# A change to a kernel

A Trainium2 kernel in raw Bass. Each change is traced through the code before it is run; then its result is given, and at the end why.

## The inputs

From the reference program:

~~~python
D_MODEL = 1024
BATCH = 1
SEQ = 512
DEPTH = 1
CHUNK = 64
EPS = 1e-6
FFN_DIM = 2816
GLA_HEADS = 4
GLA_DK = D_MODEL // 2
GLA_DV = D_MODEL
GLA_HK = GLA_DK // GLA_HEADS
GLA_HV = GLA_DV // GLA_HEADS
GLA_GK_RANK = 16
GLA_GATE_NORM = 16.0
SSM_D_INNER = 2 * D_MODEL
SSM_HEADDIM = 64
SSM_HEADS = SSM_D_INNER // SSM_HEADDIM
SSM_GROUPS = 8
SSM_HPG = SSM_HEADS // SSM_GROUPS
SSM_DSTATE = 128
SSM_CONV = 4
SSM_CONV_DIM = SSM_D_INNER + 2 * SSM_GROUPS * SSM_DSTATE
ATT_HEADS = 16
ATT_HD = D_MODEL // ATT_HEADS
ATT_W = ATT_HEADS * ATT_HD
ATT_LEFT_CHUNKS = 8
ATT_MAX_REL = 256
N_BRANCH = 3
IN_SIZES = (GLA_DK, GLA_DK, GLA_DV, GLA_DV, GLA_GK_RANK, SSM_D_INNER, SSM_CONV_DIM, SSM_HEADS, ATT_W, ATT_W, ATT_W, N_BRANCH * D_MODEL)
N_IN = sum(IN_SIZES)
kernel_name = 'hybrid_gla_ssd_chunkattn_macaron'
F32 = jnp.float32
~~~

The reference program's inputs, by name, type and shape:

~~~text
x: float32 [1, 512, 1024]
ffn1_norm: float32 [1, 1024]
ffn1_w_gate: float32 [1, 1024, 2816]
ffn1_w_up: float32 [1, 1024, 2816]
ffn1_w_down: float32 [1, 2816, 1024]
mix_norm: float32 [1, 1024]
w_in: float32 [1, 1024, 15408]
gla_w_gk: float32 [1, 16, 512]
gla_b_gk: float32 [1, 512]
gla_norm: float32 [1, 256]
ssm_conv_w: float32 [1, 4, 4096]
ssm_conv_b: float32 [1, 4096]
ssm_dt_bias: float32 [1, 32]
ssm_A_log: float32 [1, 32]
ssm_D: float32 [1, 32]
ssm_norm: float32 [1, 2048]
attn_rel_bias: float32 [1, 513, 16]
gate_bias: float32 [1, 3072]
w_branch_gla: float32 [1, 1024, 1024]
w_branch_ssm: float32 [1, 2048, 1024]
w_branch_attn: float32 [1, 1024, 1024]
w_out: float32 [1, 1024, 1024]
ffn2_norm: float32 [1, 1024]
ffn2_w_gate: float32 [1, 1024, 2816]
ffn2_w_up: float32 [1, 1024, 2816]
ffn2_w_down: float32 [1, 2816, 1024]
final_norm: float32 [1024]
~~~

## The kernel

This version passes the check below. Parts that the changes do not touch are left out, as marked.

~~~python
from contextlib import ExitStack
import numpy as np
import concourse.bass as bass
from concourse import mybir
F32 = mybir.dt.float32
F32R = mybir.dt.float32r
ALU = mybir.AluOpType
ACT = mybir.ActivationFunctionType
P = 128
T = 512
D = 1024
KT = D // P
FFN = 2816
FT = FFN // P
TT = T // P
CH = 64
NCH = T // CH
HG = 4
NG = 8
HPG = 4
HS = NG * HPG
NQ = 4
EPS = 1e-6
# ... lines 24 to 71 left out
    def read(self):
        return self.turn + 2
# ... lines 74 to 91 stand in the diff
        "gla_a_done": 1, "gla_kt_turned": 1, "gla_u_done": 2, "gla_o_done": 1, "gla_turned": 1,
        "att_s": 2, "att_s_mid": 2, "att_turned": 4, "att_pv": 2,
# ... lines 94 to 96 left out
def after(name, r, j=0):
    return PER[name] * (r + 1) + j + 1
def last(name, r):
    return PER[name] * (r + 1) + PER[name] if not isinstance(r, int) or r >= 0 else PER[name]
def build(nc, a, out):
    ctx = ExitStack()
    with ctx:
        def sb(name, shape, dt=F32, stack=None):
            return (stack or ctx).enter_context(nc.sbuf_tensor(name, shape, dt))
# ... lines 106 to 114 left out
        SH = sb("SH", [P, 2 * NG, T], F32R)
# ... lines 116 to 121 left out
        ones = sb("ones", [P, P])
        after_s = sb("after_s", [P, P])
# ... lines 124 to 129 stand in the diff
        SC = sb("SC", [P, 32, HS])
        gconv = sb("gconv", [P, 20])
        ggrp = sb("ggrp", [P, 6])
        gsc = sb("gsc", [P, 32, HPG])
# ... lines 134 to 143 left out
        MSH = sb("MSH", [P, 2 * T], F32R, early)
# ... lines 145 to 163 left out
        XT = sb("XT", [P, 2, T], F32, w)
        BT = sb("BT", [P, T], F32, w)
        CT = sb("CT", [P, T], F32, w)
        CV = sb("CV", [P, 2, T], F32, w)
# ... lines 168 to 173 left out
        XDT = sb("XDT", [P, TT, 256], F32, w)
        XTE = sb("XTE", [P, TT, 256], F32, w)
# ... lines 176 to 178 left out
        XD = sb("XD", [P, TT, 256], F32, w)
        BK = sb("BK", [P, TT, P], F32, w)
        prep = ExitStack()
        MSL = sb("MSL", [P, 2 * T], F32R, prep)
        prep.close()
        M = sb("M", [P, TT, HPG, CH], F32, w)
# ... lines 185 to 187 left out
        Y = sb("Y", [P, TT, 256], F32, w)
        ssm_dump = sb("ssm_dump", [P, 256], F32, w)
        ss4 = sb("ss4", [P, TT], F32, w)
# ... lines 191 to 202 left out
        GO = sb("GO", [P, TT, 256], F32, w)
# ... lines 204 to 222 left out
        AQ, AK = [None, None], [None, None]
# ... lines 224 to 229 left out
        PT = sb("PT", [P, 2, 2 * T], F32, w)
# ... lines 231 to 241 left out
        G = ctx.enter_context(nc.psum_tensor("G", [P, 3, T], F32))
        I01 = ctx.enter_context(nc.psum_tensor("I01", [P, 2 * T], F32))
        I2 = ctx.enter_context(nc.psum_tensor("I2", [P, T], F32))
        I34 = ctx.enter_context(nc.psum_tensor("I34", [P, 2 * T], F32))
        sems = {}
# ... lines 247 to 266 left out
        dt_act, dt_dve, dt_pe, dt_pool = sem("dt_act"), sem("dt_dve"), sem("dt_pe"), sem("dt_pool")
# ... lines 268 to 274 left out
        def inc(ins, name):
            return ins.then_inc(sems[name], 1)
        HID0, GATE0, RES0 = 2, 1, 2
        def update(c):
            bank, k = c % 2, c // 2 % 2
            return (I01, I34)[c // 4][:, bank * T + k * 256:bank * T + (k + 1) * 256]
        def bc(ap, n):
# ... lines 282 to 287 stand in the diff
            if col < 2 * T:
                return (I01, I34)[e][:, col:col + width]
# ... lines 290 to 292 left out
        def _(sp):
# ... lines 294 to 304 left out
            sp.wait_ge(consts, N_CONSTS)
# ... lines 306 to 316 left out
        def _(pool):
# ... lines 318 to 320 left out
            def link(ins):
                step[0] += 1
                ins.then_inc(consts, 1)
# ... lines 324 to 329 stand in the diff
                                         pattern=[[-1, P]], channel_multiplier=1))
            link(nc.gpsimd.affine_select(out=after_s[:], in_=ones[:], compare_op=ALU.is_gt, fill=0.0, base=0,
                                         pattern=[[-1, P]], channel_multiplier=1))
            link(nc.gpsimd.memset(after_s[CH:P, 0:CH], 0.0))
            link(nc.gpsimd.tensor_copy(after_r[:], after_s[:]))
            link(nc.gpsimd.affine_select(out=upto_t[:], in_=ones[:], compare_op=ALU.is_ge, fill=0.0, base=0,
                                         pattern=[[1, P]], channel_multiplier=-1))
            link(nc.gpsimd.memset(upto_t[0:CH, CH:P], 0.0))
            link(nc.gpsimd.tensor_copy(causal[0:CH, :], upto_t[0:CH, 0:CH]))
            link(nc.gpsimd.tensor_copy(causal[CH:P, :], upto_t[CH:P, CH:P]))
            assert step[0] == N_CONSTS
            def norm(k):
# ... lines 342 to 359 stand in the diff
                pool.wait_ge(sems["gla_var"], after("gla_var", hd))
                inc(nc.gpsimd.tensor_tensor(rstd4[:], var4[:], minus_half[:], ALU.pow), "gla_rstd")
            def ffn(f):
# ... lines 363 to 366 left out
                with pool.Fori(0, FT // 3) as i:
                    for t in range(3):
                        tile(3 * i + t + 1, (t + 1) % 3)
            def da_split():
                da = SC[:, 0:4, :].rearrange("p j h -> p (j h)")
                pool.wait_ge(dt_dve, DA_READY)
                nc.gpsimd.tensor_copy(DAH[:], da).then_inc(dt_pool, 1)
                pool.wait_ge(dt_pool, 1)
                nc.gpsimd.tensor_copy(SC[:, 24:28, :].rearrange("p j h -> p (j h)"),
                                      DAH[:].bitcast(F32)).then_inc(dt_pool, 1)
                nc.gpsimd.tensor_tensor(SC[:, 28:32, :].rearrange("p j h -> p (j h)"), da, DAH[:].bitcast(F32),
                                        ALU.subtract).then_inc(dt_pool, 1)
            for m in range(POOL_SQUARES):
# ... lines 380 to 382 left out
                dst = sq_pool if m else acc_pool
                nc.gpsimd.tensor_tensor(dst[:], h[:, m, :], h[:, m, :], ALU.mult).then_inc(pool_squared, 1)
                if m:
                    pool.wait_ge(pool_squared, 2 * m)
                    nc.gpsimd.tensor_tensor(acc_pool[:], acc_pool[:], sq_pool[:], ALU.add).then_inc(pool_squared, 1)
# ... lines 388 to 396 left out
            for m in range(KT):
                pool.wait_ge(uh_ready, 16 + m + 1)
# ... lines 399 to 407 stand in the diff
            nc.gpsimd.memset(RM[:].rearrange("p (c t) -> p c t", t=CH)[:, :, 0:1], 0.0).then_inc(gk_pool, 1)
# ... lines 409 to 419 left out
        def _(pe):
            for name, k in ROUND["tensor"].items():
                pe.sem_inc(sems[name], k)
            mm = nc.tensor.matmul
# ... lines 424 to 433 left out
            def fm(dst, n, RH, RL):
                need_slab(n)
                blocks(dst, n, 0, KT, RH, RL, True, True).then_inc(slab_done, 1)
# ... lines 437 to 456 left out
            def tm_tile(n, wn, j, thirds=range(3)):
# ... lines 458 to 460 left out
                dst = G[:, (wn + j // 2).slot, (j % 2) * 256:(j % 2 + 1) * 256]
# ... lines 462 to 473 left out
            def norm_total(k):
                pe.wait_ge(acc_updated, RES0 + 8 * k + 8)
                if k == 0:
                    pe.wait_ge(consts, N_CONSTS)
# ... lines 478 to 515 left out
            def half(c):
                return slice(CH * (c % 2), CH * (c % 2) + CH)
# ... lines 518 to 523 left out
            def dt_sums():
                pe.wait_ge(dt_dve, DA_READY)
                da = SC[:, 0:4, :].rearrange("p j h -> p (j h)")
                mm(I01[:, T:T + 128], upto_t[:], da, start=True, stop=True)
                mm(I01[:, T + 128:T + 256], after_s[:], da, start=True, stop=True)
                for c in range(NCH):
                    dst = I2[:, 32 * (c // 2):32 * (c // 2) + 32] if c % 2 else \
# ... lines 531 to 533 left out
            def ssm_turn(g):
                pe.wait_ge(sems["conv_done"], last("conv_done", g))
                pe.wait_ge(sems["ssm_lo"], last("ssm_lo", g - 1))
# ... lines 537 to 544 left out
                pe.wait_ge(sems["da_hi_masked"], last("da_hi_masked", g))
                pe.wait_ge(sems["da_lo_masked"], last("da_lo_masked", g))
                pe.wait_ge(sems["ssm_y"], after("ssm_y", g - 1, 0))
                for s in range(2):
                    dst = I34[:, s * T:(s + 1) * T]
                    mm(dst, after_r[:], MSH[:, s * T:(s + 1) * T], start=True, stop=False)
                    ins = mm(dst, after_r[:], MSL[:, s * T:(s + 1) * T], start=False, stop=True)
                inc(ins, "seg_done")
            def ssm_cb_u(g):
                pe.wait_ge(sems["b_copied"], after("b_copied", g))
                for c in range(NCH):
                    ins = mm(I2[half(c), (c // 2) * CH:(c // 2 + 1) * CH], BT[:, c * CH:(c + 1) * CH],
# ... lines 557 to 562 stand in the diff
                             start=True, stop=True)
                inc(ins, "u_done")
                pe.wait_ge(sems["decay_exp"], after("decay_exp", g))
                for c in range(4, 7):
                    ins = mm(update(c), BK[half(c), c // 2, :], XTE[half(c), c // 2, :],
# ... lines 568 to 578 stand in the diff
                pe.wait_ge(sems["ssm_chain"], last("ssm_chain", g))
                for c in range(NCH):
                    ins = mm(I34[half(c), (c // 2) * 256:(c // 2 + 1) * 256], CT[:, c * CH:(c + 1) * CH],
# ... lines 582 to 588 stand in the diff
                                                  src[:, j, f * P:(f + 1) * P], ident[:])
                inc(ins, done)
# ... lines 591 to 645 left out
            pe.wait_ge(dt_act, 6)
            SSM_KINDS = ("fm", "fm", "fm", "fm", "tm")
# ... lines 648 to 654 stand in the diff
            ssm_turn(g)
            ssm_cb_u(g)
            output_half(n + 1, wn + 1, 0)
            ssm_inter(g)
# ... lines 659 to 665 stand in the diff
            pe.wait_ge(lr_ready, 1)
            pe.wait_ge(wgk_split, 2)
            for hd in range(HG):
                dst = (I01[:, 0:T], I01[:, T:], I34[:, 0:T], I34[:, T:])[hd]
                ins = mm(dst, WGK[:, hd * P:(hd + 1) * P], LR[:], start=True, stop=True)
# ... lines 671 to 673 left out
            with pe.Fori(0, 2) as i:
# ... lines 675 to 690 left out
            def gla_u(hd):
# ... lines 692 to 694 left out
                pe.wait_ge(sems["gla_o_ready"], last("gla_o_ready", hd - 1))
# ... lines 696 to 703 left out
            def gla_o(hd):
# ... lines 705 to 711 left out
                for c in range(NCH):
                    j, s = c // 2, half(c)
                    ins = mm(I01[s, j * 256:(j + 1) * 256], GA[s, j, :], GV[s, j, :], start=False, stop=True,
# ... lines 715 to 717 left out
            project(At(N_GLA), At(W_GLA), GLA_KINDS, {})
            pe.wait_ge(gk_dve, GK_EVICTED)
# ... lines 720 to 726 stand in the diff
                    for t in range(4):
                        bank_read(At(W_ATT + 6 * q + t))
# ... lines 729 to 731 left out
                for e, i in ((1, 1), (0, 3), (1, 3), (0, 2), (1, 2), (0, 1), (1, 0), (0, 0)):
                    s = half(e)
# ... lines 734 to 753 left out
            def att_pv(q, f):
# ... lines 755 to 759 left out
                for b in range(TT):
                    for e in range(2):
                        src = PT2[:, e, :] if b == 2 else PT[:, e, PT_OFF[b]:PT_OFF[b] + (TT - b) * P]
# ... lines 763 to 781 left out
                        j, third = divmod(k - 24, 3)
                        tm_tile(n, wn, j, (third,))
# ... lines 784 to 790 stand in the diff
            BRANCH = ((NH, NL), (GH, GL), (NH, NL), (AH, AL))
            def merge2_part(kind, n, wn):
# ... lines 793 to 827 left out
        def _(act):
# ... lines 829 to 834 left out
            A = nc.scalar.activation
            def hi(n):
                if isinstance(n.value, int) and n.value >= N_SLABS:
                    return
                act.wait_ge(slab_landed[n.slot], 16 * n.turn + 16)
                if n.k >= RING:
                    act.wait_ge(slab_done, n.value - RING + 1)
                nc.scalar.copy(WH[:, n.slot, :], RAW[:, n.slot, :]).then_inc(split_hi, 1)
            def raw_hi(m, stage):
# ... lines 844 to 848 left out
                A(UH[:, bass.ds(m, 1), :].rearrange("p a t -> p (a t)"), h[:, bass.ds(m, 1), :].rearrange("p a t -> p (a t)"),
                  ACT.Copy, scale=cst[:, bass.ds((C_N1, C_NM, C_N2)[k] + m, 1)]).then_inc(uh_ready, 1)
            def square(m, k, slot, wait=True):
# ... lines 852 to 855 left out
                A(sq[:, slot, :], h[:, bass.ds(m, 1), :].rearrange("p a t -> p (a t)"), ACT.Square).then_inc(squared, 1)
# ... lines 857 to 861 left out
            def ffn(f):
                n0, nd = (N_FFN1, N_DOWN1) if f == 0 else (N_FFN2, N_DOWN2)
                act.preload_act_table_set("silu_and_others")
                def tile(ft, n, t):
# ... lines 866 to 868 left out
                    A(hid[:, t, :], hid[:, t, :], ACT.Silu).then_inc(gate_ready, 1)
# ... lines 870 to 892 left out
            def dt_exp():
                act.wait_ge(dt_dve, DT_ABS)
                A(dtw[:, 2, :], dtw[:, 1, :], ACT.Exp, scale=-1.0).then_inc(dt_act, 1)
                A(minus_a[:], cst[:, C_ALOG:C_ALOG + HS], ACT.Exp).then_inc(dt_act, 1)
            def decay_exps():
                act.wait_ge(dt_pe, 2)
                flat = SC[:].rearrange("p r h -> p (r h)")
                A(flat[:, 12 * HS:16 * HS], I01[:, T:T + 128], ACT.Exp).then_inc(dt_act, 1)
# ... lines 901 to 907 stand in the diff
                else:
                    act.wait_ge(slab_done, n.value + 1)
                act.wait_ge(sems["conv_const"], after("conv_const", p))
# ... lines 911 to 917 stand in the diff
                    act.wait_ge(raw_taps, t + 1)
                else:
                    act.wait_ge(g_free[wn.slot], wn.read)
                inc(A(TH[:, t % 2, :], CV[:, t % 2, :], ACT.Tanh), "conv_tanh")
            def z_tanh(p, n, wn):
                act.wait_ge(slab_done, n.value + 2)
                act.wait_ge(sems["conv_done"], last("conv_done", p))
# ... lines 925 to 946 stand in the diff
                    inc(A(dstH[:, bass.ds(k0 + f, 1), :].rearrange("p a t -> p (a t)"), src[:, f * T:(f + 1) * T],
                          ACT.Copy, scale=scale[f]), name)
            ssm_norm_cols = [ggrp[:, f:f + 1] for f in range(2)]
            gla_norm_cols = [cst[:, C_GN + f:C_GN + f + 1] for f in range(2)]
            def gate_tanh(wn, slot, n, col):
                act.wait_ge(slab_done, n.value + 1)
                A(gate_th[:, slot, :], G[:, wn.slot, :], ACT.Tanh, bias=half_gate_bias[:, bass.ds(col, 1)],
                  scale=0.5).then_inc(g_free[wn.slot], 1)
            hi(At(0))
# ... lines 956 to 966 left out
            for m in range(KT):
# ... lines 968 to 970 left out
                nc.scalar.copy(NH[:, m, :], un[:, m, :]).then_inc(uh_ready, 1)
            hi(At(N_SMALL + 5))
            act.wait_ge(half_bias, 1)
            def ssm_first():
# ... lines 975 to 979 left out
                conv_begin(0, 2, n + 2, wn + 2)
                conv_tanh(0, 1, wn + 1)
                hi(n + 6)
                conv_begin(0, 3, n + 3, wn + 3)
                nc.scalar.copy(LR[:], dtv[0:LR_ROWS, :]).then_inc(lr_split, 1)
# ... lines 985 to 987 left out
                z_tanh(0, n + 4, wn + 4)
# ... lines 989 to 999 stand in the diff
            ssm_first()
            with act.Fori(0, NG - 1) as i:
                ssm_round(i + 1, At(N_SSM + 6, i, 6), At(W_SSM + 6, i, 6), i)
            g = NG - 1
            n, wn = At(N_MERGE1), At(W_MERGE1)
            gate_tanh(wn, 0, n, KT)
            hi(n + 3)
            ssm_copy_exp(g)
            hi(n + 4)
# ... lines 1009 to 1014 stand in the diff
            act.preload_act_table_set("natural_log_exp_and_others")
            for hd in range(HG):
                act.wait_ge(gk_dve, 2 * (hd + 1))
                A(EX[:, hd, :], EX[:, hd, :], ACT.Exp, scale=-1.0).then_inc(gk_act, 1)
                act.wait_ge(gk_act, 2 * hd + 1)
                A(EX[:, hd, :], EX[:, hd, :], ACT.Ln, bias=1.0).then_inc(gk_act, 1)
            act.preload_act_table_set("exp_and_others")
            with act.Fori(0, 2) as i:
# ... lines 1023 to 1038 left out
            def gla_proj(p, n, wn, inner):
                act.wait_ge(slab_done, n.value + 1)
                act.wait_ge(sems["gla_qt"], last("gla_qt", p - 1))
                nc.scalar.copy(QR[:], G[:, wn.slot, :]).then_inc(g_free[wn.slot], 1)
                hi(n + 3)
                if inner is not None:
                    act.wait_ge(sems["gla_kt_turned"], after("gla_kt_turned", inner))
# ... lines 1046 to 1078 left out
            def att_out(q, t, n, wn):
# ... lines 1080 to 1082 left out
                dst = (AQ, AK)[kind][par][:, f, :]
# ... lines 1084 to 1096 left out
            def att_exp(q, f, e):
                act.wait_ge(sems["att_neg"], after("att_neg", q, 2 * f + e))
                for i in range(TT):
                    o = P_OFF[i]
                    ins = A(PR[:, e, o:o + (i + 1) * P], PR[:, e, o:o + (i + 1) * P], ACT.Exp, bias=ngm[:, e, i:i + 1],
                            accum_out=rs[:, e, i:i + 1])
# ... lines 1103 to 1127 left out
            def merge2_part(nt, kind, n, wn, ahead=True):
# ... lines 1129 to 1132 left out
                if kind == 3:
                    act.wait_ge(m_final, nt + 1)
                    A(MH[:, bass.ds(nt, 1), :].rearrange("p a t -> p (a t)"),
                      merged[:, bass.ds(nt, 1), :].rearrange("p a t -> p (a t)"), ACT.Copy,
                      scale=0.5).then_inc(mh_ready, 1)
# ... lines 1138 to 1180 left out
        def _(dve):
# ... lines 1182 to 1190 left out
            def lo(n):
                if isinstance(n.value, int) and n.value >= N_SLABS:
                    return
                dve.wait_ge(split_hi, n.value + 1)
                V.tensor_tensor(WL[:, n.slot, :], RAW[:, n.slot, :], WH[:, n.slot, :].bitcast(F32),
                                ALU.subtract).then_inc(split_lo, 1)
            def accumulate(m, k, slot):
                dve.wait_ge(squared, 8 * k + m + 1)
                dve.wait_ge(acc_updated, RES0 + 8 * k + m)
                V.tensor_tensor(acc[:], acc[:], sq[:, slot, :], ALU.add).then_inc(acc_updated, 1)
# ... lines 1201 to 1208 left out
            def norm_rms(k):
                dve.wait_ge(norm_sums, k + 1)
                V.tensor_scalar(var4[:], I2[:, 0:TT], 1.0 / D, EPS, ALU.mult, ALU.add).then_inc(norm_var, 1)
# ... lines 1212 to 1214 left out
            def take_rms(k):
                dve.wait_ge(norm_bc, k + 1)
                V.tensor_copy(rms[:], I34[:, 0:T]).then_inc(rms_ready, 1)
                dve.wait_ge(rms_ready, k + 1)
            def residual(m, k, n, bank, scale):
                dve.wait_ge(slab_done, n.value + 1)
                V.scalar_tensor_tensor(tile_of(h, m), I01[:, bank * T:(bank + 1) * T], scale, tile_of(h, m),
                                       ALU.mult, ALU.add).then_inc(h_updated, 1)
# ... lines 1223 to 1260 left out
            def dt_logits():
                v, size = dtw[:, 0, :], dtw[:, 1, :]
                dve.wait_ge(dt_pe, 1)
                V.tensor_tensor(v.rearrange("p (j h) -> p j h", h=HS),
                                I01[:, 0:128].rearrange("p (j h) -> p j h", h=HS),
                                over_tiles(cst[:, C_DTB:C_DTB + HS]), ALU.add).then_inc(dt_dve, 1)
                dve.wait_ge(dt_dve, 1)
                V.scalar_tensor_tensor(size, v, -1.0, v, ALU.mult, ALU.max).then_inc(dt_dve, 1)
            def dt_reciprocal():
                dve.wait_ge(dt_act, 1)
                V.tensor_scalar(dtw[:, 3, :], dtw[:, 2, :], 2.0, None, ALU.add).then_inc(dt_dve, 1)
                dve.wait_ge(dt_dve, 3)
                V.reciprocal(dtw[:, 5, :], dtw[:, 3, :]).then_inc(dt_dve, 1)
            def dt_softplus():
# ... lines 1275 to 1277 left out
                def link(ins):
                    step[0] += 1
                    ins.then_inc(dt_dve, 1)
                    dve.wait_ge(dt_dve, step[0])
# ... lines 1282 to 1293 left out
            def dt_to_end():
                dve.wait_ge(dt_act, 6)
                te = SC[:, 8:12, :].rearrange("p j h -> p (j h)")
                V.tensor_tensor(te, te, SC[:, 4:8, :].rearrange("p j h -> p (j h)"), ALU.mult).then_inc(dt_dve, 1)
# ... lines 1298 to 1319 left out
            def conv_consts(p):
                dve.wait_ge(sems["conv_begun"], last("conv_begun", p - 1))
                inc(V.tensor_scalar(gconv[:], cst[:, bass.ds(C_CONV + 20 * p, 20)], 0.5, None, ALU.mult), "conv_const")
                dve.wait_ge(sems["conv_const"], after("conv_const", p))
# ... lines 1324 to 1333 stand in the diff
                inc(V.tensor_copy(ggrp[:], cst[:, bass.ds(C_GRP + 6 * g, 6)]), "group_norm")
            taps_n = [0]
            taps_base = [0]
            def conv_taps(p, t, n, wn, taps_back=(1, 2, 3)):
                raw = isinstance(p, int)
                cv, src = CV[:, t % 2, :], raw_x(t) if raw else G[:, wn.slot, :]
                dve.wait_ge(sems["conv_begun"], after("conv_begun", p, t))
                for back in taps_back:
                    ins = V.scalar_tensor_tensor(cv[:, back:T], src[:, 0:T - back],
# ... lines 1343 to 1348 left out
                if back == 3:
                    ins.then_inc(raw_taps if raw else g_free[wn.slot], 1)
            def conv_silu(p, t):
                dve.wait_ge(sems["conv_tanh"], after("conv_tanh", p, t))
                if t < 3:
                    dve.wait_ge(sems["cb_done" if t == 2 else "xb_turned"],
                                last("cb_done" if t == 2 else "xb_turned", p - 1))
                else:
                    dve.wait_ge(sems["inter_done"], last("inter_done", p - 1))
                dst = (XT[:, 0, :], XT[:, 1, :], BT[:], CT[:])[t]
                inc(V.scalar_tensor_tensor(dst, TH[:, t % 2, :], 1.0, CV[:, t % 2, :], ALU.add, ALU.mult), "conv_done")
            def z_silu(p, wn):
                for s in range(2):
                    dve.wait_ge(sems["z_tanh"], after("z_tanh", p, s))
                    V.scalar_tensor_tensor(ZS[:, 2 * s:2 * s + 2, :].rearrange("p j c -> p (j c)"), TH[:, s, :], 1.0,
                                           G[:, (wn + s).slot, :], ALU.add,
                                           ALU.mult).then_inc(g_free[(wn + s).slot], 1)
            def rows(k):
                return bc(gsc[:, 4 * k:4 * k + 4, :].rearrange("p j r -> p (j r)"), CH)
            def heads(ap):
# ... lines 1369 to 1379 stand in the diff
                                    causal[:].unsqueeze(1).to_broadcast([P, TT, CH]), ALU.mult), "cb_masked")
                dve.wait_ge(sems["cb_masked"], after("cb_masked", g))
                dve.wait_ge(sems["decay_exp"], after("decay_exp", g))
                inc(V.tensor_tensor(M[:], M[:], CBM[:].unsqueeze(2).to_broadcast([P, TT, HPG, CH]), ALU.mult),
                    "m_ready")
            def ssm_chain(g):
                dve.wait_ge(sems["inter_done"], last("inter_done", g - 1))
                dve.wait_ge(sems["ssm_squares"], last("ssm_squares", g - 1))
                k = 0
                for c in range(7):
# ... lines 1390 to 1392 left out
                        inc(V.tensor_copy(SS[:, 1, :], u), "ssm_chain")
                        k += 1
                    else:
                        dve.wait_ge(sems["ssm_chain"], after("ssm_chain", g, k - 1))
# ... lines 1397 to 1399 left out
                        dve.wait_ge(sems["ssm_chain"], after("ssm_chain", g, k - 1))
                        inc(V.tensor_tensor(SS[:, c + 1, :], ST[:], u, ALU.add), "ssm_chain")
                        k += 1
                assert k == PER["ssm_chain"]
            def ssm_y(g):
                dve.wait_ge(sems["inter_done"], after("inter_done", g))
                dve.wait_ge(sems["ssm_turned"], last("ssm_turned", g - 1))
                yf = Y[:].rearrange("p j c -> p (j c)")
                inc(V.tensor_tensor(heads(yf), heads(I34[:]), rows(3), ALU.mult), "ssm_y")
                dve.wait_ge(sems["ssm_y"], after("ssm_y", g, 0))
# ... lines 1410 to 1424 stand in the diff
                    dve.wait_ge(sems[hi_name], after(hi_name, g, f))
                    inc(V.scalar_tensor_tensor(tile_of(dL, k0 + f), src[:, f * T:(f + 1) * T], scale[f],
                                               tile_of(dH, k0 + f).bitcast(F32), ALU.mult, ALU.subtract), name)
            def take_output(wn, gate_wn, n, slot, nt):
                dve.wait_ge(g_free[gate_wn.slot], gate_wn.read)
                dve.wait_ge(slab_done, n.value + 1)
                dst = gate_th[:, slot, :] if nt is None else tile_of(merged, nt)
                V.scalar_tensor_tensor(dst, gate_th[:, slot, :], 1.0, G[:, wn.slot, :],
                                       ALU.add, ALU.mult).then_inc(g_free[wn.slot], 1)
            def merge2_part(nt, kind, n, wn, gate_wn):
                if kind in (1, 3):
# ... lines 1436 to 1439 left out
                    V.tensor_tensor(tile_of(merged, nt), tile_of(merged, nt), gate_th[:, kind // 2, :],
                                    ALU.add).then_inc(m_final if kind == 3 else m_sum, 1)
# ... lines 1442 to 1461 left out
            dve.wait_ge(consts, N_CONSTS)
            ffn(0)
            norm_mixer()
            def ssm_first():
# ... lines 1466 to 1476 left out
                conv_silu(0, 1)
                conv_taps(0, 2, n + 2, wn + 2)
                lo(n + 6)
                conv_silu(0, 2)
                conv_taps(0, 3, n + 3, wn + 3)
                conv_silu(0, 3)
                dve.wait_ge(lr_split, 1)
                V.tensor_tensor(LR[64:LR_ROWS, :], dtv[64:LR_ROWS, :], LR[64:LR_ROWS, :].bitcast(F32),
# ... lines 1485 to 1490 stand in the diff
                lo(n + 8)
            def ssm_round(p, n, wn, inner):
                conv_consts(p)
# ... lines 1494 to 1508 stand in the diff
                evict_lo(I01, SH, SL, 2 * inner, ssm_norm_cols, "ssm_hi", inner, "ssm_lo")
                group_scalars(p)
                lo(n + 8)
            ssm_norm_cols = [ggrp[:, f:f + 1] for f in range(2)]
            gla_norm_cols = [cst[:, C_GN + f:C_GN + f + 1] for f in range(2)]
            ssm_first()
            with dve.Fori(0, NG - 1) as i:
# ... lines 1516 to 1536 left out
            for hd in range(HG):
                src = (I01[:, 0:T], I01[:, T:], I34[:, 0:T], I34[:, T:])[hd]
                V.tensor_scalar(BB[:, hd, :], src, cst[:, C_GB + hd:C_GB + hd + 1], None, ALU.add).then_inc(gk_dve, 1)
# ... lines 1540 to 1552 left out
            for hd in range(HG):
# ... lines 1554 to 1558 left out
                V.tensor_tensor_scan(BB[:, hd, :], RM[:], TB[:, hd % 2, :], 0.0, ALU.mult, ALU.add).then_inc(gk_dve, 1)
# ... lines 1560 to 1564 left out
            def gla_proj(p, n, wn, inner):
# ... lines 1566 to 1587 left out
                dve.wait_ge(sems["gla_o_ready"], last("gla_o_ready", p - 1))
# ... lines 1589 to 1608 left out
            def gla_out(hd):
                dve.wait_ge(sems["gla_squares"], last("gla_squares", hd))
                inc(V.tensor_scalar(var4[:], gss4[:], 4.0 / 256, 4 * EPS, ALU.mult, ALU.add), "gla_var")
                dve.wait_ge(sems["gla_rstd"], last("gla_rstd", hd))
                dve.wait_ge(sems["gla_turned"], last("gla_turned", hd - 1))
# ... lines 1614 to 1618 left out
            def att_score(q, f, e):
# ... lines 1620 to 1624 left out
                for i in (3, 2, 0, 1):
                    o, wd = P_OFF[i], (i + 1) * P
                    inc(V.tensor_tensor_reduce(out=PR[:, e, o:o + wd], in0=head_psum(e, o, wd), in1=bias[:, e, T - wd:T],
                                               scale=1.0, scalar=-3.0e38, op0=ALU.add, op1=ALU.max,
                                               accum_out=mx[:, e, i:i + 1]), "att_scored")
# ... lines 1630 to 1697 left out
            norm_rms(3)
            dve.wait_ge(norm_bc, 4)
# ... lines 1700 to 1706 stand in the diff
GK_EVICTED = 2 * HG
P_OFF = {3: 0, 2: 512, 0: 896, 1: 1024}
PT_OFF = {0: 0, 1: 512, 3: 896, 2: 1024}
# ... lines 1710 to 1795 left out
~~~

## The check

Each version is built for the chip and then run in the instruction-level simulator with its race detector on. The run must end, and the outputs must be finite and agree with the reference within bounds. A version can fail by a data race, a semaphore race, a deadlock, NaN or inf, wrong values, a read of memory that it has not written, or a refusal by the build. The simulator fills memory that was never written with NaN and refuses most reads of bytes that still belong to an earlier tile.

## Change 1, to the kernel above

~~~diff
--- before.py
+++ after.py
@@ -74,18 +74,18 @@
 ROUND = {
     "scalar": {
         "conv_begun": 4, "conv_tanh": 4, "x_copied": 1, "b_copied": 1, "decay_exp": 1, "z_tanh": 2,
-        "ssm_squares": 4, "ssm_hi": 2,
+        "ssm_squares": 4, "ssm_scaled_act": 2, "ssm_hi": 2,
         "gla_exp": 1, "gla_kt_copied": 1, "gla_r_tanh": 2, "gla_squares": 4, "gla_hi": 2,
         "att_p": 4, "att_pt_a": 4, "att_hi": 2,
     },
     "vector": {
         "conv_const": 1, "group_const": 1, "group_norm": 1, "da_hi_masked": 1, "xdt_ready": 1, "xte_ready": 1, "cb_masked": 1,
-        "m_ready": 1, "conv_done": 4, "ssm_chain": 13, "ssm_y": 4, "ssm_var": 1, "ssm_scaled": 4, "ssm_lo": 2,
+        "m_ready": 1, "conv_done": 4, "ssm_chain": 13, "ssm_y": 4, "ssm_scaled": 2, "ssm_lo": 2,
         "gla_t": 2, "gla_qh": 1, "gla_qt": 1, "gla_kh": 1, "gla_a_masked": 1, "gla_chain": 7, "gla_var": 1,
         "gla_o_ready": 4, "gla_lo": 2,
         "att_scored": 16, "att_neg": 4, "att_recip": 4, "att_scaled": 16, "att_pt_b": 6, "att_lo": 2,
     },
-    "gpsimd": {"da_lo_masked": 1, "xd_ready": 1, "ssm_rstd": 1, "gla_rstd": 1},
+    "gpsimd": {"da_lo_masked": 1, "ssm_var": 1, "ssm_rstd": 1, "gla_rstd": 1},
     "tensor": {
         "xb_turned": 1, "seg_done": 1, "cb_done": 1, "u_done": 2, "intra_done": 1, "inter_done": 1,
         "ssm_turned": 1,
@@ -124,6 +124,7 @@
         upto_t = sb("upto_t", [P, P])
         causal = sb("causal", [P, CH])
         minus_half = sb("minus_half", [P, TT])
+        four_eps = sb("four_eps", [P, TT])
         LR = sb("LR", [LR_ROWS, T], F32R)
         var4 = sb("var4", [P, TT])
         rstd4 = sb("rstd4", [P, TT])
@@ -282,6 +283,7 @@
             return ap.unsqueeze(len(ap.shape)).to_broadcast(list(ap.shape) + [n])
         def raw_x(t):
             return (XT[:, 0, :], XT[:, 1, :], BT[:], CT[:])[t]
+        causal_all = causal[:].unsqueeze(1).unsqueeze(1).to_broadcast([P, TT, HPG, CH])
         def over_tiles(ap):
             return ap.unsqueeze(1).to_broadcast([P, TT, HS])
         def head_psum(e, col, width):
@@ -324,6 +326,7 @@
                 pool.wait_ge(consts, step[0])
             link(nc.gpsimd.memset(ones[:], 1.0))
             link(nc.gpsimd.memset(minus_half[:], -0.5))
+            link(nc.gpsimd.memset(four_eps[:], 4 * EPS))
             link(nc.gpsimd.memset(wgk_raw, 0.0))
             link(nc.gpsimd.memset(ident[:], 0.0))
             link(nc.gpsimd.affine_select(out=ident[:], in_=ident[:], compare_op=ALU.not_equal, fill=1.0, base=0,
@@ -342,18 +345,15 @@
                 pool.wait_ge(norm_var, k + 1)
                 nc.gpsimd.tensor_tensor(rstd4[:], var4[:], minus_half[:], ALU.pow).then_inc(norm_rstd, 1)
             def da_lo(g):
-                pool.wait_ge(sems["group_const"], after("group_const", g))
                 pool.wait_ge(sems["intra_done"], last("intra_done", g - 1))
-                inc(nc.gpsimd.tensor_tensor(MSL[:].rearrange("p (q t) -> p q t", t=CH),
-                                            bc(gsc[:, 28:32, :].rearrange("p j r -> p (j r)"), CH),
-                                            causal[:].unsqueeze(1).to_broadcast([P, TT * HPG, CH]), ALU.mult),
+                inc(nc.gpsimd.tensor_tensor(MSL[:].rearrange("p (j r t) -> p j r t", j=TT, t=CH),
+                                            bc(SC[:, 28:32, bass.ds(HPG * g, HPG)], CH), causal_all, ALU.mult),
                     "da_lo_masked")
             def ssm(g):
-                pool.wait_ge(sems["xte_ready"], after("xte_ready", g))
-                pool.wait_ge(sems["group_norm"], after("group_norm", g))
-                d = ggrp[:, 2:6].unsqueeze(1).unsqueeze(3).to_broadcast([P, TT, HPG, CH])
-                x4 = XD[:].rearrange("p j (r c) -> p j r c", r=HPG)
-                inc(nc.gpsimd.tensor_tensor(x4, x4, d, ALU.mult), "xd_ready")
+                pool.wait_ge(sems["ssm_squares"], last("ssm_squares", g))
+                pool.wait_ge(sems["ssm_scaled"], last("ssm_scaled", g - 1))
+                pool.wait_ge(sems["ssm_scaled_act"], last("ssm_scaled_act", g - 1))
+                inc(nc.gpsimd.tensor_tensor(var4[:], ss4[:], four_eps[:], ALU.add), "ssm_var")
                 pool.wait_ge(sems["ssm_var"], after("ssm_var", g))
                 inc(nc.gpsimd.tensor_tensor(rstd4[:], var4[:], minus_half[:], ALU.pow), "ssm_rstd")
             def gla(hd):
@@ -399,9 +399,12 @@
                 nc.gpsimd.tensor_tensor(NL[:, m, :], un[:, m, :], NH[:, m, :].bitcast(F32),
                                         ALU.subtract).then_inc(ul_ready, 1)
             da_split()
-            with pool.Fori(0, NG) as i:
-                da_lo(i)
+            pool.wait_ge(dt_pool, DA_SPLIT)
+            da_lo(0)
+            with pool.Fori(0, NG - 1) as i:
+                da_lo(i + 1)
                 ssm(i)
+            ssm(NG - 1)
             pool.wait_ge(sems["ssm_lo"], last("ssm_lo", NG - 1))
             nc.gpsimd.memset(RM[:], 1.0).then_inc(gk_pool, 1)
             pool.wait_ge(gk_pool, 1)
@@ -557,6 +560,7 @@
                              CT[:, c * CH:(c + 1) * CH], start=True, stop=True)
                 inc(ins, "cb_done")
                 pe.wait_ge(sems["xte_ready"], after("xte_ready", g))
+                pe.wait_ge(sems["xdt_ready"], after("xdt_ready", g))
                 pe.wait_ge(sems["x_copied"], after("x_copied", g))
                 for c in range(4):
                     ins = mm(update(c), BK[half(c), c // 2, :], XTE[half(c), c // 2, :],
@@ -568,11 +572,11 @@
                              start=True, stop=True)
                 inc(ins, "u_done")
             def ssm_intra():
-                for c in range(NCH):
-                    j, s = c // 2, half(c)
+                for j in range(TT):
                     for rr in range(HPG):
-                        ins = mm(I01[s, j * 256 + rr * CH:j * 256 + (rr + 1) * CH], M[s, j, rr, :],
-                                 XDT[s, j, rr * CH:(rr + 1) * CH], start=True, stop=True)
+                        for s in (half(0), half(1)):
+                            ins = mm(I01[s, j * 256 + rr * CH:j * 256 + (rr + 1) * CH], M[s, j, rr, :],
+                                     XDT[s, j, rr * CH:(rr + 1) * CH], start=True, stop=True)
                 inc(ins, "intra_done")
             def ssm_inter(g):
                 pe.wait_ge(sems["m_ready"], after("m_ready", g))
@@ -582,7 +586,8 @@
                              SS[:, c, :], start=True, stop=True)
                 inc(ins, "inter_done")
             def turn_back(src, dst, ready, g, done):
-                pe.wait_ge(sems[ready], last(ready, g))
+                for name in ready:
+                    pe.wait_ge(sems[name], last(name, g))
                 for f in range(2):
                     for j in range(TT):
                         ins = nc.tensor.transpose(dst[:, f * T + j * P:f * T + (j + 1) * P],
@@ -648,7 +653,7 @@
             with pe.Fori(0, NG - 1) as i:
                 project(At(N_SSM + 6, i, 6), At(W_SSM + 6, i, 6), SSM_KINDS, {
                     0: lambda: ssm_turn(i), 1: lambda: ssm_cb_u(i), 3: lambda: (ssm_inter(i), ssm_intra()),
-                    7: lambda: turn_back(Y, I01, "ssm_scaled", i, "ssm_turned")})
+                    7: lambda: turn_back(Y, I01, ("ssm_scaled", "ssm_scaled_act"), i, "ssm_turned")})
             g = NG - 1
             n, wn = At(N_MERGE1), At(W_MERGE1)
             output(n, wn, NH, NL)
@@ -659,7 +664,7 @@
             ssm_intra()
             output(n + 2, wn + 2, NH, NL)
             output_half(n + 3, wn + 3, 0)
-            turn_back(Y, I01, "ssm_scaled", g, "ssm_turned")
+            turn_back(Y, I01, ("ssm_scaled", "ssm_scaled_act"), g, "ssm_turned")
             need_slab(n + 4)
             output_part(n + 4, wn + 1, KT, 2 * KT - 2, SH, SL, False, False)
             pe.wait_ge(sems["ssm_lo"], last("ssm_lo", NG - 1))
@@ -720,7 +725,7 @@
             for hd in range(HG - 1):
                 project(At(N_GLA + 6 * (hd + 1)), At(W_GLA + 6 * (hd + 1)), GLA_KINDS, {
                     0: lambda: gla_a(hd), 1: lambda: gla_u(hd), 4: lambda: gla_o(hd),
-                    8: lambda: turn_back(GO, I34, "gla_o_ready", hd, "gla_turned")})
+                    8: lambda: turn_back(GO, I34, ("gla_o_ready",), hd, "gla_turned")})
             def att_s(q, f):
                 par = q % 2
                 if f == 0:
@@ -784,7 +789,7 @@
             hd = HG - 1
             for begin, end, then in (
                     (0, 6, lambda: gla_a(hd)), (6, 10, lambda: gla_u(hd)), (10, 18, lambda: gla_o(hd)),
-                    (18, 28, lambda: turn_back(GO, I34, "gla_o_ready", hd, "gla_turned"))):
+                    (18, 28, lambda: turn_back(GO, I34, ("gla_o_ready",), hd, "gla_turned"))):
                 att_pieces(0, begin, end)
                 then()
             att_pieces(0, 28, PIECES)
@@ -901,7 +906,7 @@
                 A(flat[:, 8 * HS:12 * HS], I01[:, T + 128:T + 256], ACT.Exp).then_inc(dt_act, 1)
                 for odd, src in enumerate((I01[:, T + 256:T + 384], I2[:, 0:128])):
                     A(SC[:, 16 + odd:24:2, :], src.rearrange("p (c h) -> p c h", h=HS), ACT.Exp).then_inc(dt_act, 1)
-            def conv_begin(p, t, n, wn):
+            def conv_begin(p, t, n, wn, weights=True):
                 raw = isinstance(p, int)
                 if raw:
                     act.wait_ge(g_free[wn.slot], wn.read)
@@ -911,7 +916,7 @@
                 act.wait_ge(sems["conv_done"], after("conv_done", p, t - 2))
                 inc(A(CV[:, t % 2, :], raw_x(t) if raw else G[:, wn.slot, :], ACT.Identity,
                       bias=gconv[:, 5 * t + 4:5 * t + 5], scale=gconv[:, 5 * t + 3:5 * t + 4]), "conv_begun")
-                if not raw:
+                if weights and not raw:
                     hi(n + 3)
             def conv_tanh(p, t, wn):
                 if isinstance(p, int):
@@ -925,22 +930,33 @@
                 for s in range(2):
                     inc(A(TH[:, s, :], G[:, (wn + s).slot, :], ACT.Tanh, scale=0.5), "z_tanh")
                 hi(n + 3)
-            def ssm_copy_exp(g):
+            def ssm_copy_exp(g, n=None):
                 act.wait_ge(sems["xb_turned"], after("xb_turned", g))
                 act.wait_ge(sems["ssm_y"], last("ssm_y", g - 1))
-                inc(nc.scalar.copy(XD[:].rearrange("p j c -> p (j c)"), I01[:]), "x_copied")
+                act.wait_ge(sems["group_norm"], after("group_norm", g))
+                for rr in range(HPG):
+                    ins = A(XD[:, :, rr * CH:(rr + 1) * CH],
+                            I01[:].rearrange("p (j c) -> p j c", j=TT)[:, :, rr * CH:(rr + 1) * CH], ACT.Copy,
+                            scale=ggrp[:, 2 + rr:3 + rr])
+                inc(ins, "x_copied")
                 act.wait_ge(sems["u_done"], last("u_done", g - 1))
                 inc(nc.scalar.copy(BK[:].rearrange("p j c -> p (j c)"), I2[:]), "b_copied")
+                if n is not None:
+                    hi(n)
                 act.wait_ge(sems["seg_done"], after("seg_done", g))
                 inc(A(M[:].rearrange("p j r t -> p (j r t)"), I34[:], ACT.Exp), "decay_exp")
-            def squares(src, dump, dst, name, g):
+            def squares(src, dump, dst, name, g, scale=1.0):
                 for j in range(TT):
                     act.wait_ge(sems[name], after(name, g, j - 1))
-                    inc(A(dump[:], src(j), ACT.Square, accum_out=dst[:, j:j + 1]), name)
+                    inc(A(dump[:], src(j), ACT.Square, scale=scale, accum_out=dst[:, j:j + 1]), name)
             def ssm_squares(g):
                 act.wait_ge(sems["ssm_y"], last("ssm_y", g))
                 act.wait_ge(sems["ssm_chain"], last("ssm_chain", g))
-                squares(lambda j: Y[:, j, :], ssm_dump, ss4, "ssm_squares", g)
+                squares(lambda j: Y[:, j, :], ssm_dump, ss4, "ssm_squares", g, 1.0 / 16)
+            def ssm_scale(g):
+                act.wait_ge(sems["ssm_rstd"], last("ssm_rstd", g))
+                for j in range(TT // 2):
+                    inc(A(Y[:, j, :], Y[:, j, :], ACT.Copy, scale=rstd4[:, j:j + 1]), "ssm_scaled_act")
             def evict_hi(src, dstH, k0, scale, turned, g, name):
                 act.wait_ge(sems[turned], last(turned, g))
                 for f in range(2):
@@ -989,11 +1005,13 @@
                 hi(n + 8)
             def ssm_round(p, n, wn, inner):
                 for t in range(4):
-                    conv_begin(p, t, n + t, wn + t)
+                    conv_begin(p, t, n + t, wn + t, t > 0)
                     if t == 0:
-                        ssm_copy_exp(inner)
+                        ssm_copy_exp(inner, n + 3)
+                    if t == 3:
+                        ssm_squares(inner)
                     conv_tanh(p, t, wn + t)
-                ssm_squares(inner)
+                ssm_scale(inner)
                 z_tanh(p, n + 4, wn + 4)
                 evict_hi(I01, SH, 2 * inner, ssm_norm_cols, "ssm_turned", inner, "ssm_hi")
                 hi(n + 8)
@@ -1009,6 +1027,7 @@
             gate_tanh(wn + 2, 1, n + 2, KT + 1)
             hi(n + 5)
             ssm_squares(g)
+            ssm_scale(g)
             evict_hi(I01, SH, 2 * g, ssm_norm_cols, "ssm_turned", g, "ssm_hi")
             for s in (6, 7, 8):
                 hi(n + s)
@@ -1324,10 +1343,10 @@
             def group_scalars(g):
                 inc(V.tensor_copy(gsc[:], SC[:, :, bass.ds(HPG * g, HPG)]), "group_const")
                 dve.wait_ge(sems["group_const"], after("group_const", g))
-                dve.wait_ge(sems["intra_done"], last("intra_done", g - 1))
-                da = gsc[:, 24:28, :].rearrange("p j r -> p (j r)")
-                inc(V.tensor_tensor(MSH[:].rearrange("p (q t) -> p q t", t=CH), bc(da, CH),
-                                    causal[:].unsqueeze(1).to_broadcast([P, TT * HPG, CH]), ALU.mult), "da_hi_masked")
+            def da_hi(g):
+                dve.wait_ge(sems["seg_done"], after("seg_done", g - 1))
+                inc(V.tensor_tensor(MSH[:].rearrange("p (j r t) -> p j r t", j=TT, t=CH),
+                                    bc(SC[:, 24:28, bass.ds(HPG * g, HPG)], CH), causal_all, ALU.mult), "da_hi_masked")
             def group_norm(g):
                 dve.wait_ge(sems["ssm_hi"], last("ssm_hi", g - 1))
                 dve.wait_ge(sems["ssm_lo"], last("ssm_lo", g - 1))
@@ -1369,11 +1388,11 @@
                 return ap.rearrange("p (q c) -> p q c", c=CH)
             def ssm_x(g):
                 dve.wait_ge(sems["x_copied"], after("x_copied", g))
+                inc(V.tensor_tensor(XTE[:].rearrange("p j (r c) -> p (j r) c", c=CH), heads(I01[:]), rows(2),
+                                    ALU.mult), "xte_ready")
                 dve.wait_ge(sems["intra_done"], last("intra_done", g - 1))
-                inc(V.tensor_tensor(XDT[:].rearrange("p j (r c) -> p (j r) c", c=CH), heads(XD[:].rearrange("p j c -> p (j c)")), rows(1),
+                inc(V.tensor_tensor(XDT[:].rearrange("p j (r c) -> p (j r) c", c=CH), heads(I01[:]), rows(1),
                                     ALU.mult), "xdt_ready")
-                inc(V.tensor_tensor(XTE[:].rearrange("p j (r c) -> p (j r) c", c=CH), heads(XD[:].rearrange("p j c -> p (j c)")), rows(2),
-                                    ALU.mult), "xte_ready")
             def ssm_m(g):
                 dve.wait_ge(sems["cb_done"], after("cb_done", g))
                 inc(V.tensor_tensor(CBM[:], I2[:, 0:256].rearrange("p (j t) -> p j t", t=CH),
@@ -1410,15 +1429,13 @@
                 dve.wait_ge(sems["intra_done"], after("intra_done", g))
                 inc(V.tensor_tensor(yf, yf, I01[:], ALU.add), "ssm_y")
                 dve.wait_ge(sems["ssm_y"], after("ssm_y", g, 1))
-                dve.wait_ge(sems["xd_ready"], after("xd_ready", g))
+                dve.wait_ge(sems["x_copied"], after("x_copied", g))
                 inc(V.tensor_tensor(yf, yf, XD[:].rearrange("p j c -> p (j c)"), ALU.add), "ssm_y")
                 dve.wait_ge(sems["ssm_y"], after("ssm_y", g, 2))
                 inc(V.tensor_tensor(yf, yf, ZS[:].rearrange("p j c -> p (j c)"), ALU.mult), "ssm_y")
             def ssm_scale(g):
-                dve.wait_ge(sems["ssm_squares"], last("ssm_squares", g))
-                inc(V.tensor_scalar(var4[:], ss4[:], 1.0 / 256, 4 * EPS, ALU.mult, ALU.add), "ssm_var")
                 dve.wait_ge(sems["ssm_rstd"], last("ssm_rstd", g))
-                for j in range(TT):
+                for j in range(TT // 2, TT):
                     inc(V.tensor_scalar(Y[:, j, :], Y[:, j, :], rstd4[:, j:j + 1], None, ALU.mult), "ssm_scaled")
             def evict_lo(src, dH, dL, k0, scale, hi_name, g, name):
                 for f in range(2):
@@ -1485,6 +1502,7 @@
                                 ALU.subtract).then_inc(lr_ready, 1)
                 dt_to_end()
                 dve.wait_ge(dt_pool, DA_SPLIT)
+                da_hi(0)
                 group_scalars(0)
                 z_silu(0, wn + 4)
                 lo(n + 7)
@@ -1494,15 +1512,16 @@
                 group_norm(inner)
                 for t in range(4):
                     conv_taps(p, t, n + t, wn + t)
-                    lo(n + t + 3)
                     if t == 0:
                         ssm_x(inner)
+                    lo(n + t + 3)
                     if t == 1:
                         ssm_m(inner)
                         ssm_chain(inner)
-                    if t == 3:
+                    conv_silu(p, t)
+                    if t == 2:
                         ssm_y(inner)
-                    conv_silu(p, t)
+                da_hi(p)
                 ssm_scale(inner)
                 z_silu(p, wn + 4)
                 lo(n + 7)
@@ -1700,7 +1719,7 @@
             for m in range(KT):
                 V.scalar_tensor_tensor(h[:, m, :], h[:, m, :], cst[:, C_NF + m:C_NF + m + 1], I34[:, 0:T],
                                        ALU.mult, ALU.mult).then_inc(out_ready, 1)
-N_CONSTS = 12
+N_CONSTS = 13
 DT_ABS, DA_READY = 2, 18
 DA_SPLIT = 3
 POOL_SQUARES = 4
~~~

### Trace

1. Hunks in order.
- ROUND: adds ssm_scaled_act (2) and Pool ssm_var; ssm_scaled 4→2; xd_ready removed.
- four_eps [P,4], causal_all, a new link, N_CONSTS 13.
- Pool da_lo reads SC[:,28:32] directly and loses the group_const wait; ssm computes var4; the loop becomes da_lo(0), then da_lo(i+1), ssm(i).
- PE ssm_cb_u adds an xdt_ready wait; ssm_intra reordered (I01); turn_back takes tuples.
- ACT: hi(n+3) moves into ssm_copy_exp; XD becomes four scaled copies of I01; squares scaled 1/16; ssm_scale on Y[:,0:2]; ssm_squares moved before conv_tanh(3).
- DVE: da_hi split out (MSH); ssm_x reads I01; ssm_y waits x_copied and moves after conv_silu(2); ssm_scale on Y[:,2:4].

2. Constants and counts. There were 12 links, the four_eps memset makes 13, matching `assert step[0] == N_CONSTS`. Per round: ssm_scaled 2 increments, ssm_scaled_act 2, x_copied 1 (on the last copy), ssm_var 1. All agree with ROUND. four_eps adds 16 bytes per partition. All three turn_back callers printed pass tuples. The DVE tail for g=7 (lines 1516-1536) is left out.

3. Arithmetic. Square with scale 1/16 gives y²/256; adding four_eps reproduces `1.0/256, 4*EPS`. XD = I01 × ggrp[:,2+rr] equals the old Pool product. XTE and XDT now read the unscaled x from I01, as they did from the unscaled XD before. The values match.

4. Pool da_lo(g) writes MSL. Readers of these bytes: the seg matmuls of g-1 and, since `M` is allocated on the same bytes, the intra matmuls of g-1. `intra_done last(g-1)` = g+1 comes from the last of the intra matmuls, issued after the seg matmuls; the Trainium skill page "TensorE: Matmul & The Clock Gate" states that matmuls start and end in program order. SC[28:32] is closed by the new `dt_pool >= DA_SPLIT`. Does da_lo(i+1) ahead of ssm(i) deadlock? It needs intra_done(i), which needs m_ready(i) and ssm_chain(i), neither depending on ssm_rstd(i). No cycle. Operands are 4-D SBUF patterns with a register offset, legal for Pool as far as printed.

5. Pool ssm(g). var4 write after the previous pow read: ssm_scaled(g-1) follows ssm_rstd(g-1). rstd4 overwrite: both scale readers of g-1 are waited. ss4 rewrite by ACT in g+1: ACT passed `ssm_rstd last(g)` in ssm_scale(g), after Pool read ss4. In gla, var4 is written by DVE after its own ssm_rstd(7) wait. Closed on each side.

6. DVE da_hi(p). `seg_done after(g-1)`: for g=0 this is 1, the preload; for g=1 it is 2, the first real increment. MSH write-after-read is closed. SC[24:28] is closed by `dve.wait_ge(dt_pool, DA_SPLIT)` before da_hi(0).

7. ACT copies into XD read ggrp after `group_norm(g)`. DVE group_norm(inner) is at the top of its round and waits only for ssm_hi and ssm_lo of inner-1, done a round earlier. The ggrp overwrite in g+1 waits ssm_hi(g), later on ACT than the copies. The last group's group_norm sits in the unprinted tail. XD write-after-read is closed by `ssm_y last(g-1)`.

8. I01 bank sharing. ACT reads I01 (both banks), then DVE reads after `x_copied`: no overlap. PE update(0..3) writes I01 after xte_ready, xdt_ready and x_copied. PE writes I2 (cb) while DVE reads I01: different banks. XTE write-after-read: x_copied(g) ← xb_turned(g), a PE instruction after the u matmuls of g-1. gsc read: group_scalars waits group_const on DVE itself. The I01 hand-off holds.

9. Moved hi and lo. ACT order at t=0: conv_begin, XD copies, BK copy, hi(n+3), then the seg_done wait. DVE: ssm_x, then lo(n+3). PE runs ssm_turn at hook 0, which needs da_hi(i), da_lo(i), conv_done(i), all from the previous round. hi order remains increasing. xdt_ready needs intra_done(g-1), long done. No cycle is visible; `project` is left out.

10. ssm_y at t=2 needs inter_done(inner) from hook 3; PE projections up to slab n+3 need g_free[wn] from conv_taps(0) and lo(n+3), both earlier. ACT ssm_squares at t=3 waits ssm_y last = 4·(inner+2), issued by DVE before conv_taps(3). conv_begin(3) precedes ssm_squares, so conv_taps(3) proceeds. ssm_y reads ZS of the previous round, rewritten only later by z_silu. conv_silu(p,3) waits conv_tanh(3), after squares. No deadlock.

11. Y. ACT scales j=0,1 after ssm_rstd, which follows ssm_squares last, so its own Square reads are complete. DVE scales j=2,3: disjoint bytes in SBUF. PE waits both semaphores. The rewrite of Y waits ssm_turned(g-1).

12. ssm_intra reordered. half(0) is partitions 0:64, half(1) is 64:128. Operands `M[s, j, rr, :]` and `XDT[s, j, ...]` start at partition 0 or 64 with K=64, so s picks the row tile; the output I01[s] picks the column tile. Bank: j·256·4 bytes, so j=0,1 fall in the first bank, j=2,3 in the second.
 - First trips: (j0,r0,s0) tile (0,0), cols 0:64; (j0,r0,s1) tile (64,64), cols 0:64; (j0,r1,s0).
 - Middle: (j1,r3,s1) then (j2,r0,s0) crosses banks. Last: (j3,r3,s1).
 Every neighbouring pair is now two row tiles writing one bank with no semaphore. Is that a collision? The Trainium skill page "PSUM — Partial Sum Buffer" quotes that different row tiles may not access one bank at once, and states the measured error for two row tiles in one bank × quadrant; column tiles may share a bank on disjoint partitions. Here s0 writes quadrants 0-1 and s1 quadrants 2-3, so no bank × quadrant is shared. The measured rule closes it; the coarser quoted sentence, taken per bank, would not, and that remains the residual risk.

13. Written bits. Each intra matmul has start=True and stop=True, so the first_mm clears touch bits only and nothing accumulates onto these outputs. Each (s, j, rr) block is written once, 32 matmuls as before. `inc(ins, "intra_done")` sits on the last one, which ends last. The I01 write-after-read against ssm_chain is closed by `ssm_chain last(g)` in ssm_inter, issued just before.

14. M overwrite by decay_exp(g): seg_done(g) follows intra(g-1) on PE. I34 overwrite by seg waits ssm_y(g-1, 0). I01 overwrite by ssm_turn waits ssm_lo(g-1). These chains remain closed after the moves.

15. Weighing. No certain fault came out of the printed lines: counts agree, values are equivalent, the moved waits form no cycle. Two possible faults remain: a bank conflict flagged on the interleaved ssm_intra matmuls, and a mismatch in the unprinted DVE tail. The riskiest new cross-engine access is DVE reading I01 in ssm_x before PE overwrites it, closed by `pe.wait_ge(sems["xdt_ready"], after("xdt_ready", g))`. The version is expected to pass.

Verdict before the run: it passes the check (chance of passing: 72 in 100).

### Result

The version passed the check. It also gave the right result on a Trainium2 chip.

## Why change 1 passed

A near version failed with a data race:

~~~text
PsumBankConflict: PSUM bank conflict (core 0): DVE READ(I01) and the earlier Activation READ(I01) both use PSUM bank 3, partitions 0-31, and nothing orders them: the earlier instruction is Activation instruction #181 and engine DVE is only synchronized with Activation instructions through #176.
Prior Instruction I-5932 : ACT Activation out=[dt.float32@XD_set+192:[[1024, 128], [256, 4], [1, 64]]] in=[dt.float32@I01_set+192:[[1024, 128], [256, 4], [1, 64]], 0, dt.float32@ggrp_set+5:[[6, 128], [1, 1]], 0] func=ActivationFunctionType.Copy  update:S[x_copied]++1
[cut]
~~~

From that version to this one (the hunks that bear on the fault; 5 others are left out):

~~~diff
--- before.py
+++ after.py
@@ -1386,5 +1388,5 @@
                 return ap.rearrange("p (q c) -> p q c", c=CH)
             def ssm_x(g):
-                dve.wait_ge(sems["xb_turned"], after("xb_turned", g))
+                dve.wait_ge(sems["x_copied"], after("x_copied", g))
                 inc(V.tensor_tensor(XTE[:].rearrange("p j (r c) -> p (j r) c", c=CH), heads(I01[:]), rows(2),
                                     ALU.mult), "xte_ready")
~~~

The change moves the XTE and XDT products onto PSUM: `ssm_x` now reads `heads(I01[:])` on DVE, while `ssm_copy_exp` reads the same I01 on ACT in four scaled copies, each strided over both banks and all 128 partitions. Both readers depend on the same transposes, so a wait on `xb_turned` alone lets them start together.

The deciding rule is in the Trainium skill page "PSUM — Partial Sum Buffer": two different engines on one bank × quadrant collide, a read against a read included, and colliding readers mostly get wrong data. The message applies the same rule.

The line that keeps it right is `dve.wait_ge(sems["x_copied"], after("x_copied", g))` at the head of `ssm_x`. It was already in the passing kernel, guarding the XD read, and now also hands I01 from ACT to DVE. `inc(ins, "x_copied")` sits on the last of the four copies.

The near version waited on `xb_turned` there. Its message names I-5932, the copy at `XD_set+192` with scale `ggrp_set+5`: rr = 3, since 3·64 = 192 and 2 + 3 = 5, carrying `S[x_copied]++1`. The DVE instruction is not printed; it is likely the XTE product, the first read after that wait. The near version on a chip: not run.

The trace in hindsight. The forecast was right. Step 8 decided it: "ACT reads I01 (both banks), then DVE reads after `x_copied`". It cited no rule for read against read, and step 15 named the `xdt_ready` wait as the closing line instead of this one. Step 2 miscounts: the diff prints four `turn_back` callers, not three, and all four pass tuples. Step 12 overstates with "Every neighbouring pair": the pair (j1,r3,s1), (j2,r0,s0) writes two banks, as the step itself notes. Neither slip touches the verdict. Steps 2, 5, 7, 9, 10 and 14 rest partly on left-out lines: the DVE tail, `project`, the middle of `ssm_turn`. The simulator pass settles the tail counts and shows no conflict flagged on the interleaved `ssm_intra` matmuls of step 12; the chip run gave right values with them.

To carry over. When a DVE read moves from an SBUF copy to the PSUM source that ACT also reads, check that it and ACT's reads of that bank are ordered, one way or the other (here DVE waits for ACT's last read), and not merely that it waits for the PE write. Two readers on different engines, with nothing ordering them, collide on one bank × quadrant.
